# A change to a kernel

A Trainium2 kernel in raw Bass. Each change is traced through the code before it is run; then its result is given, and at the end why.

## The inputs

From the reference program:

~~~python
D_MODEL = 1024
BATCH = 1
SEQ = 512
DEPTH = 1
HG_WIDTH = D_MODEL // 2
HG_HEAD_DIM = 128
HG_HEADS = HG_WIDTH // HG_HEAD_DIM
ML_WIDTH = D_MODEL - HG_WIDTH
ML_V_DIM = 128
ML_HEADS = ML_WIDTH // ML_V_DIM
ML_QK_DIM = ML_V_DIM // 2
D_MIX = HG_WIDTH + ML_WIDTH
CONV_WIDTH = 4
D_FF = 2816
CHUNK = 64
EPS = 1e-6
SPLIT_SIZES = (HG_WIDTH, HG_WIDTH, HG_WIDTH, HG_WIDTH,
               ML_HEADS * ML_QK_DIM, ML_HEADS * ML_QK_DIM,
               ML_WIDTH, ML_WIDTH,
               ML_HEADS, ML_HEADS)
D_IN = 4 * HG_WIDTH + 2 * ML_HEADS * ML_QK_DIM + 2 * ML_WIDTH + 2 * ML_HEADS
DEPTH_2 = 2
MEM_LEN = 256
SGU_BLOCK = 128
A_GROUPS = 4
A_WIDTH = D_MODEL // 2
A_GROUP_DIM = A_WIDTH // A_GROUPS
POOL_WINDOWS = (2, 4, 8, 16)
B_WIDTH = D_MODEL // 2
B_GROUP_DIM = B_WIDTH // len(POOL_WINDOWS)
C_WIDTH = D_MODEL
CONV_K = 3
XATTN_HEADS = 4
XATTN_HEAD_DIM = D_MODEL // XATTN_HEADS
D_FF_2 = ((8 * D_MODEL // 3 + 127) // 128) * 128
FFN_CONV_K = 3
LN_EPS = 1e-5
def setup_inputs(seed=0):
    out = dict(first_inputs(seed))
    for name, value in second_inputs(seed + 1).items():
        if name != "x":
            out[name + "_2"] = value
    return out
def setup_inputs(seed=0):
    import zlib
    import numpy as np
    out = dict(_drawn_inputs(seed))
    spreads = {}
    factors = {'conv_b': 4.13,
     'sgu_ln_g_2': 6.784,
     'sgu_ln_b_2': 24.619,
     'sgu_b_2': 3.022,
     'ffn_conv_b_2': 8.0,
     'pool_scale_2': 3.492}
    for name, (base, spread) in spreads.items():
        noise = np.random.default_rng([zlib.crc32(name.encode()), seed]).standard_normal(out[name].shape)
        drawn = base * np.exp(spread * noise) if base else spread * noise
        out[name] = __import__('jax').numpy.asarray(drawn.astype(out[name].dtype))
    for name, factor in factors.items():
        out[name] = (out[name] * factor).astype(out[name].dtype)
    return out
~~~

## The kernel

This version passes the check below. Parts that the changes do not touch are left out, as marked.

~~~python
import concourse.bass as bass
from concourse import mybir
from contextlib import ExitStack
P = 128
T = 512
D = 1024
KD = D // P
FF = 2816
KF = FF // P
MEM = 256
NT = T // P
HEADS = 4
# ... lines 13 to 16 left out
SLOTS = 4
SEVEN0, SEVEN1 = 3, KF
SEVENS = [range(SEVEN0, SEVEN1)] * 4
# ... lines 20 to 36 left out
TURN0 = {n: NT * i for i, n in enumerate(["start"] + OUTS)}
RMS_FIRST = {n: NT * i for i, n in enumerate(["down0", "mixout", "down1"])}
RMS_SECOND = {n: NT * i for i, n in enumerate(["start", "down0", "mixout"])}
LN0 = {n: NT * i for i, n in enumerate(["about", "wo0", "down2", "cout", "wo1", "down3"])}
ROWS = ["down0", "mixout", "down1", "about", "wo0", "down2", "cout", "wo1", "down3"]
# ... lines 42 to 44 left out
for _name, _n in VECTORS:
    VCOL[_name] = _c
# ... lines 47 to 52 stand in the diff
    V, S, G = nc.vector, nc.scalar, nc.gpsimd
    ctx = ExitStack()
    with ctx:
        KB = 1024
        BASE = 1152
        X0 = 107 * KB
        slab = ctx.enter_context(nc.sbuf_tensor("slab", [P, 57040], f32))
        def at(name, shape, dt, off):
            return nc.alloc_sbuf_tensor_at(name, shape, dt, offset=BASE + int(off))
# ... lines 62 to 69 stand in the diff
        C0 = X0 + 112 * KB + 512
        ident = at("ident", [P, P], f32, C0)
        ones = at("ones", [P, P], f32, C0 + 512)
        vec = at("vec", [P, N_VEC], f32, C0 + 1024)
        C1 = C0 + 1024 + (N_VEC * 4 + 31) // 32 * 32
        small = at("small", [P, 8], f32, C1)
        eps6, eps5, one, primed, eps24 = (small[:, n:n + 1] for n in range(5))
        stat = at("stat", [P, NT, 8], f32, C1 + 32)
        bnl = at("bnl", [P, NT, 12], f32, C1 + 160)
        tri = at("tri", [P, 2, P], f32, C1 + 352)
        A0 = 0
        def arena(name, shape, dt, kb):
            return at(name, shape, dt, A0 + kb * KB)
        h32 = arena("h32", [P, KF, T], f32, 0)
        gate_t = [arena(f"gate_t{n}", [P, T], f32, kb) for n, kb in enumerate((44, 48))]
# ... lines 85 to 101 stand in the diff
        xn = arena("xn", [P, 2, D], f32, 8)
        junk = arena("junk", [P, D], f32, 16)
# ... lines 104 to 125 left out
        wg_hi = arena("wg_hi", [P, KD, P], f32r, 84)
        wg_lo = arena("wg_lo", [P, KD, P], f32r, 88)
# ... lines 128 to 149 left out
        PAD = 16
# ... lines 151 to 160 left out
        yc = arena("yc", [P, KD, T], f32, 8)
# ... lines 162 to 169 stand in the diff
        v_lo = arena("v_lo", [P, 2, D], f32r, 96.5)
        q_hi = arena("q_hi", [P, 4, T], f32r, 8.125)
        q_lo = arena("q_lo", [P, 4, T], f32r, 16.125)
        pe_at = arena("pe_at", [P, 2, NT, MEM], f32, 24.25)
# ... lines 174 to 182 left out
        w_loaded = [sem(f"w_loaded{s}") for s in range(SLOTS)]
        w_hi_done = sem("w_hi_done")
        w_split = sem("w_split")
        gemm_done = sem("gemm_done")
# ... lines 187 to 223 left out
        h_high = sem("h_high")
# ... lines 225 to 227 left out
        t_sum = sem("t_sum")
        t_high = sem("t_high")
        t_split = sem("t_split")
# ... lines 231 to 236 left out
        product_done = sem("product_done")
# ... lines 238 to 240 left out
        SIG = {n: sem(n) for n in """gate_rows_mm c_columns_mm mlstm_m_mm mlstm_scores_mm mlstm_num_mm mlstm_den cum_decay_mm
            rows_taken hgrn_taken hgate_in q_decayed mgate_raw
            keys_transposed rest_decay_mm state_add_mm level_scores_mm hgrn_out_mm attn_scores_mm probs_transposed
            attn_out_mm spatial_mm pool_mm mlstm_weight mlstm_square mlstm_rms gate_w_hi
            lb_sigmoid mconv_start mqk_ready f_row_log mlstm_v exp_neg_m
            mlstm_gate hgrn_input logf_ready cum_decay keys_fm rest_decay q_decay
# ... lines 247 to 291 left out
        UP_GEN = ("start", "mixout", "wo0", "wo1")
# ... lines 293 to 322 left out
        def stage(u):
            return slice(2 * (u % SLOTS), 2 * (u % SLOTS) + 2)
        def block_b(t, k, n):
            return t[:, 4 * k:4 * k + 4, n * 256:n * 256 + 256]
# ... lines 327 to 332 left out
            return t[:, :, :].rearrange("p h (n two c) -> p (h n) two c", two=2, c=hs)
# ... lines 334 to 342 stand in the diff
            return bank[:, b:b + 2, :].rearrange("p b (k c) -> p (b k) c", c=P)
        def turn_bank(name, t):
            return 4 + 2 * (t % 2) if name in ("about", "cout") else 2 * t
        block = ctx.enter_context(nc.Block())
        @block.sync
        def _(sp):
            def stream(phase, first=0, last=None):
                for u in range(first, UNITS[phase] if last is None else last):
                    g = U0[phase] + u
                    if g >= SLOTS:
                        sp.wait_ge(*unit_used(g - SLOTS))
                    sp.dma_start(raw[:, g % SLOTS, :], a["w_full"][g]).then_inc(w_loaded[g % SLOTS], 16)
            def gain_rows(stage, n=2):
                sp.dma_start(rows_ab[:, 0:n, :], a["rows"][ROWS.index(stage), :, 0:n, :]).then_inc(rows_in, 16)
# ... lines 357 to 369 left out
            sp.wait_ge(gemm_done, gemm_at("up0", SEVEN1 - 1))
# ... lines 371 to 383 left out
            sp.wait_ge(gemm_done, gemm_at("up1", SEVEN1 - 1))
# ... lines 385 to 402 left out
            sp.wait_ge(gemm_done, gemm_at("up2", SEVEN1 - 1))
# ... lines 404 to 406 left out
            sp.dma_start(mem_raw[:, :, :], a["mem"]).then_inc(mem_in, 16)
            stream("cin", 4, 8)
            sp.wait_ge(a_lo_tok, TURN0["down2"] + NT)
# ... lines 410 to 413 left out
            sp.wait_ge(a_lo_tok, TURN0["cout"] + NT)
# ... lines 415 to 419 left out
            sp.wait_ge(gemm_done, gemm_at("up3", SEVEN1 - 1))
# ... lines 421 to 431 left out
        def _(gp):
            def low_odd(gen, src, hi=a_hi, lo=a_lo):
                for k in (5, 7, 1, 3) if gen == "about" else (1, 3, 5, 7):
                    gp.wait_ge(a_hi_k, hi_at(gen, k))
                    G.tensor_tensor(lo[:, k, :], src(k), hi[:, k, :], ALU.subtract).then_inc(a_odd, 1)
            def rest_weight_sums(f, u):
                j, w = NTH_SEVEN[f, u], raw[:, (U0[f"up{f}"] + u) % SLOTS, :]
                s2, s4 = s23_raw[:, j % 2, 0:QS], s4_raw[:, j % 2, :]
                gp.wait_ge(first_sum, j + 1)
                at = list(SEVENS[f]).index(u)
                if at >= 2:
                    gp.wait_ge(gemm_done, gemm_at(f"up{f}", SEVENS[f][at - 2], 0))
                G.tensor_tensor(s2, w[:, 2 * QS:3 * QS], w[:, 0:QS], ALU.subtract).then_inc(second_sum, 1)
                gp.wait_ge(second_sum, j + 1)
                G.tensor_tensor(s4, w[:, QS:2 * QS], s2, ALU.subtract).then_inc(rest_sums, 1)
# ... lines 447 to 453 stand in the diff
                    rest_weight_sums(f, u)
            up(0)
            for l, hs in enumerate(LEVELS):
# ... lines 457 to 467 left out
                G.tensor_tensor(d[:, :, 0, :], mid, g[:, :, 0, :], ALU.subtract).then_inc(SIG["level_diff"], 1)
            gp.wait_ge(SIG["q_decay"], 1)
            gp.wait_ge(SIG["hgrn_input"], 6)
            G.tensor_tensor(q_dec[:, :, :], q_dec[:, :, :], q_fm[:, :, :], ALU.mult).then_inc(SIG["q_decayed"], 1)
            low_odd("mixout", lambda k: hgate[:, k, :] if k < HEADS else mgate[:, k - HEADS, :], m_hi, m_lo)
            up(1)
            low_odd("about", lambda k: ug[:, k, :] if k < 4 else pool[1][:, k - 4, PAD:PAD + T])
            low_odd("wo0", lambda k: o32[:, k % 2, :], o_hi, o_lo)
            up(2)
            low_odd("cout", lambda k: yc[:, k, :], y_hi, y_lo)
            low_odd("wo1", lambda k: o32[:, k % 2, :], o_hi, o_lo)
            up(3)
# ... lines 480 to 493 stand in the diff
                        last = mm(bank[:, b + m, cols], w[:, s, c0:c0 + P], act_in[:, k, cols],
                                  start=(k == 0 and j == 0), stop=(k == KD - 1 and j == 2))
                return last
            def feature_units(name, first, last):
                for u in range(first, last):
                    pe.wait_ge(w_split, U0[name] + u + 1)
                    bank_wait(name, u)
                    for m in range(2):
                        feature_tile(name, u, m, slice(0, T)).then_inc(gemm_done, 1)
            def product(b, weights, c0, moving, first):
                (w, low), (m_high, m_low) = weights, moving
                for k in range(KD // 2):
                    for i, (st, mv) in enumerate(((w, m_high), (low, m_high), (w, m_low))):
# ... lines 507 to 522 stand in the diff
                w = w_hi[:, s, :], w_lo[:, s, :]
                s23 = s23_hi[:, j % 2, :], s23_lo[:, j % 2, :]
                s4 = s4_hi[:, j % 2, :], s4_lo[:, j % 2, :]
                run_starts = first_of_run(f, u)
                pe.wait_ge(w_split, U0[name] + u + 1)
# ... lines 528 to 554 stand in the diff
                    if is_seven(f, u):
                        seven_unit(f, u)
# ... lines 557 to 559 left out
                    for m in range(2):
                        feature_tile(name, u, m, slice(0, T), up_bank(f, u)).then_inc(gemm_done, 1)
            def head_units(name, gen):
                early, late = slice(0, T // 2), slice(T // 2, T)
                pe.wait_ge(a_lo_tok, TURN0[gen] + 2)
# ... lines 565 to 575 left out
                turn(gen, 3)
                feature_tile(name, 1, 1, early)
                pe.wait_ge(a_lo_tok, TURN0[gen] + NT)
                for u in range(2):
                    for m in range(2):
                        feature_tile(name, u, m, late).then_inc(gemm_done, 1)
            def token_tile(name, u, t):
# ... lines 583 to 589 stand in the diff
            def token_units(name, first, last):
                for u in range(first, last):
                    pe.wait_ge(w_split, U0[name] + u + 1)
                    bank_wait(name, u)
                    for m in range(2):
                        token_tile(name, u, 2 * m)
                        token_tile(name, u, 2 * m + 1).then_inc(gemm_done, 1)
            def turn(gen, t):
                src = x if gen not in RMS_SECOND else xn
                row = t if gen not in RMS_SECOND else t % 2
                b = turn_bank(gen, t)
                pe.wait_ge(x_tok, TURN0[gen] + t + 1)
                if gen in ("about", "cout"):
                    pe.wait_ge(y_taken, Y0[gen] + NT)
                    if t >= 2:
                        pe.wait_ge(a_lo_tok, TURN0[gen] + t - 1)
# ... lines 606 to 608 left out
            def rows_part(name, u, t, acts, k_of, first, last):
                s = (U0[name] + u) % SLOTS
                hi, lo = acts
                for r in range(2):
                    k = k_of(u) + r
                    for n in range(2):
                        c0 = r * D + n * T
                        for j, (w, act_in) in enumerate(((w_hi, hi), (w_lo, hi), (w_hi, lo))):
                            done = mm(bank[:, 2 * t + n, :], act_in[:, k, tok(t)], w[:, s, c0:c0 + T],
                                      start=(first and r == 0 and j == 0), stop=(last and r == 1 and j == 2))
                return done
# ... lines 620 to 626 stand in the diff
                    for t in (0, 1, 3, 2):
                        if u == 0 and t == 0:
# ... lines 629 to 646 left out
                    part(n - 1, t).then_inc(y_done, 1)
                if name == "down3":
# ... lines 649 to 654 stand in the diff
                        for r in range(2):
                            for j, (w, act_in) in enumerate(((w_hi, h_hi), (w_lo, h_hi), (w_hi, h_lo))):
                                c0 = r * D + half * T
                                last = mm(bank[:, 2 * t + half, :], act_in[:, 2 * (u % SLOTS) + r, tok(t)], w[:, s, c0:c0 + T],
                                          start=False, stop=(u == n - 1 and r == 1 and j == 2))
                    last.then_inc(half_done if half == 0 else y_done, 1)
            def mix_out(name):
# ... lines 662 to 669 stand in the diff
                    pe.wait_ge(a_hi_k, hi_at(name, k + 1))
                    pe.wait_ge(*low_at(name, k))
                    pe.wait_ge(*low_at(name, k + 1))
                order = (2, 3, 0, 1) if name == "cout" else (0, 1, 2, 3)
                for n, half in enumerate((order[:2], order[2:])):
                    for u in range(2):
                        if n == 0:
                            ready(u)
                        for t in half:
                            if u == 0 and t == half[0]:
                                if name == "cout" and n == 1:
                                    pe.wait_ge(*freed("cin", 11))
                                elif name == "about":
                                    pe.wait_ge(*(freed("ab", 5) if n == 0 else (SIG["ab_ya"], 4)))
# ... lines 684 to 696 left out
            def piece(u, m):
                if m == 0:
                    pe.wait_ge(w_split, U0["mixin"] + u + 1)
                    bank_wait("mixin", u)
                if u in (2, 3, 8, 9):
                    token_tile("mixin", u, 2 * m)
                    token_tile("mixin", u, 2 * m + 1).then_inc(gemm_done, 1)
                else:
                    feature_tile("mixin", u, m, slice(0, T)).then_inc(gemm_done, 1)
            def mlstm_rows():
# ... lines 707 to 713 stand in the diff
            def mlstm_columns():
                pe.wait_ge(SIG["exp_neg_m"], 1)
                pe.wait_ge(SIG["c_row"], 1)
                pe.wait_ge(*freed("mixin", 9))
# ... lines 718 to 821 left out
            def mixer():
# ... lines 823 to 825 left out
                    token_tile("mixin", u, 0)
                    if u:
                        turn("down0", 3)
                    token_tile("mixin", u, 1)
# ... lines 830 to 834 left out
                        last = token_tile("mixin", u, t)
# ... lines 836 to 895 left out
                pe.wait_ge(*freed("mixin", 12))
                pe.wait_ge(*freed("mixin", 13))
# ... lines 898 to 922 left out
                part(3, 3).then_inc(y_done, 1)
# ... lines 924 to 929 stand in the diff
                pe.wait_ge(w_split, U0[phase] + u + 1)
                bank_wait(phase, u)
                for m in range(2):
                    for k in range(KD):
                        for j, (w, src) in enumerate(((w_hi, mem_hi), (w_hi, mem_lo), (w_lo, mem_hi))):
# ... lines 935 to 941 left out
                    last.then_inc(gemm_done, 1)
            def attention(layer):
                qn, wn = f"q{layer}", f"wo{layer}"
                a0 = 4 * layer
                def queries(u, m):
# ... lines 947 to 952 left out
                    feature_tile(qn, u, m, slice(0, T), 0).then_inc(gemm_done, 1)
# ... lines 954 to 1086 left out
        def _(act):
# ... lines 1088 to 1093 left out
            def split_upto(g):
                for u in range(split_to[0], min(g + 1, N_UNITS)):
                    act.wait_ge(w_loaded[u % SLOTS], 16 * (u // SLOTS + 1))
                    if unit_of(u) is not None:
                        act.wait_ge(first_sum, unit_of(u) + 1)
                    S.activation(w_hi[:, u % SLOTS, :], raw[:, u % SLOTS, :], ACT.Copy).then_inc(w_hi_done, 1)
# ... lines 1100 to 1120 left out
            def take_turned(gen, t):
                act.wait_ge(turned, TURN0[gen] + t + 1)
                S.activation(high_of(gen)[:, :, tok(t)], pair(turn_bank(gen, t)), ACT.Copy).then_inc(a_hi_tok, 1)
            def high_sums(f, u):
# ... lines 1125 to 1128 left out
                S.activation(s4_hi[:, j % 2, :], s4_raw[:, j % 2, :], ACT.Copy).then_inc(s_high, 1)
            def copy_a11b11(f, u):
                act.wait_ge(*hidden_at(f, u - 2))
                act.wait_ge(*product_at(f, u, "A11 B11"))
                S.activation(gate_t[u % 2][:, 0:256], bank[:, up_bank(f, u), 0:256], ACT.Copy).then_inc(copied, 1)
            def copy_s1t1(f, u):
                act.wait_ge(*product_at(f, u, "S1 T1"))
                S.activation(h32[:, u, 256:512], bank[:, up_bank(f, u) + 1, 0:256], ACT.Copy).then_inc(copied, 1)
            def copy_u(f, u):
                act.wait_ge(*product_at(f, u, "S2 T2"))
                S.activation(gate_t[u % 2][:, 256:512], bank[:, up_bank(f, u), 0:256], ACT.Copy).then_inc(copied, 1)
# ... lines 1140 to 1146 stand in the diff
                vc = VCOL["ffn_conv_w_2"] + 3 * KF * (f - 2)
                vb = VCOL["ffn_conv_b_2"] + KF * (f - 2)
                for n in range(KF):
# ... lines 1150 to 1157 left out
                    else:
                        act.wait_ge(gemm_done, gemm_at(name, n, 0))
# ... lines 1160 to 1177 left out
                    if n < 2:
# ... lines 1179 to 1185 stand in the diff
                        hidden_high(f, n - KF + 2)
# ... lines 1187 to 1299 left out
            def hgrn_input(u):
                act.wait_ge(gemm_done, gemm_at("mixin", u))
                if u < 2:
                    ins = S.activation(sigm[:, u, :, :], tokens(u), ACT.Sigmoid)
                elif u < 4:
                    ins = S.activation(v_tm[:, :, (u - 2) * 256:(u - 1) * 256], tokens(u), ACT.Copy)
                else:
                    ins = S.activation(q_fm[:, 2 * u - 8:2 * u - 6, :], bank[:, 2 * (u % 2):2 * (u % 2) + 2, :], ACT.Silu)
# ... lines 1308 to 1457 left out
            ab = U0["ab"]
            split_upto(ab + 3)
            for u in (0, 1):
                act.wait_ge(gemm_done, gemm_at("ab", u))
                S.activation(pool[0][:, 2 * u:2 * u + 2, PAD:PAD + T], bank[:, 2 * u:2 * u + 2, :],
                             ACT.Copy).then_inc(SIG["pool_in"], 1)
            for u in (2, 3):
                split_upto(ab + u + 2)
                b = 2 * (u % 2)
                act.wait_ge(gemm_done, gemm_at("ab", u))
# ... lines 1468 to 1470 left out
            act.wait_ge(SIG["sgu_stats"], 4)
# ... lines 1472 to 1478 stand in the diff
                S.activation(ug[:, 2 * (u - 4):2 * (u - 4) + 2, :], bank[:, 2 * (u % 2):2 * (u % 2) + 2, :],
                             ACT.Gelu_apprx_tanh).then_inc(SIG["sgu_u"], 1)
            for k in (4, 5, 6, 7, 0, 1, 2, 3):
                act.wait_ge(*((SIG["ab_ya"], k + 1) if k < 4 else (SIG["ab_yb"], k - 3)))
                src = ug[:, k, :] if k < 4 else pool[1][:, k - 4, PAD:PAD + T]
                S.activation(a_hi[:, k, :], src, ACT.Copy).then_inc(a_hi_k, 1)
            for layer in range(2):
                if layer == 1:
                    ci, cw = U0["cin"], VCOL["c_conv_w_2"]
                    for u in range(12):
                        split_upto(ci + u + 2)
                        if 1 <= u <= 8:
                            act.wait_ge(SIG["c_product"], u)
                            S.activation(yc[:, u - 1, :], ch[:, (u - 1) % 2, :], ACT.Copy,
                                         scale=vec[:, cw + 15 + u:cw + 16 + u]).then_inc(SIG["c_conv_start"], 1)
                        if u < 8:
                            b = 2 * (u % 2)
                            act.wait_ge(gemm_done, gemm_at("cin", u, 0))
                            if u >= 2:
                                act.wait_ge(SIG["c_product"], u - 2 + 1)
# ... lines 1499 to 1505 stand in the diff
                                S.activation(y_hi[:, k, :], yc[:, k, :], ACT.Copy).then_inc(a_hi_k, 1)
                end = ("about", "cout")[layer]
                kv = U0[f"kv{layer}"]
                def mem_out(u):
                    act.wait_ge(gemm_done, gemm_at(f"kv{layer}", u))
                    S.activation(kv_part(u, k_hi, v_hi), bank[:, 2 * (u % 2):2 * (u % 2) + 2, 0:MEM], ACT.Copy).then_inc(SIG["mem_kv"], 1)
# ... lines 1512 to 1520 left out
                q0 = U0[f"q{layer}"]
                w0 = U0[f"wo{layer}"]
                def queries_out(u, m):
                    act.wait_ge(gemm_done, gemm_at(f"q{layer}", u, m))
                    if u >= 2:
                        act.wait_ge(SIG["attn_scores_mm"], 4 * layer + u - 1)
                    S.activation(q_hi[:, 2 * (u % 2) + m, :], bank[:, m, :], ACT.Copy).then_inc(SIG["attn_q"], 1)
# ... lines 1528 to 1537 left out
                def transposed(g):
                    act.wait_ge(SIG["probs_transposed"], 4 * layer + g + 1)
                    S.activation(p_hi[:, g % 2, :, :], bank[:, 6:8, :], ACT.Copy).then_inc(SIG["probs_t"], 1)
                def out_high(g):
                    act.wait_ge(SIG["attn_o32"], 4 * layer + g + 1)
                    for d in range(2):
                        S.activation(o_hi[:, 2 * g + d, :], o32[:, d, :], ACT.Copy).then_inc(a_hi_k, 1)
# ... lines 1545 to 1574 left out
        def _(dve):
# ... lines 1576 to 1625 left out
            def last_ln(name):
                t = NT - 1
                halves = slice(0, T), slice(T, D)
                for n, cols in enumerate(halves):
                    dve.wait_ge(*((y_done, Y0[name] + NT) if n else (half_done, 1)))
                    link(V.scalar_tensor_tensor(x[:, t, cols], x[:, t, cols], ALPHA, bank[:, 2 * t + n, :], ALU.mult, ALU.add))
                    ins = V.bn_stats(bnl[:, t, 6 * n:6 * n + 6], x[:, t, cols])
# ... lines 1633 to 1635 left out
                for cols in halves:
                    ins = V.scalar_tensor_tensor(ln_u[:, t % 2, cols], x[:, t, cols], stat[:, t, 0:1], rows_ab[:, 0, cols],
# ... lines 1638 to 1644 left out
            def low_turned(gen, t):
                dve.wait_ge(a_hi_tok, TURN0[gen] + t + 1)
                V.tensor_tensor(low_of(gen)[:, :, tok(t)], pair(turn_bank(gen, t)), high_of(gen)[:, :, tok(t)],
                                ALU.subtract).then_inc(a_lo_tok, 1)
            def token_sums(f, which):
                def late(k):
                    return bank[:, 4 + k:8:2, :].rearrange("p t (k c) -> p t k c", c=P)
# ... lines 1652 to 1659 stand in the diff
                elif which == 2:
                    dve.wait_ge(t_sum, 3 * f + 1)
                    V.tensor_tensor(t2, late(1), t1, ALU.subtract).then_inc(t2_sum, 1)
                else:
                    dve.wait_ge(t2_sum, f + 1)
                    V.tensor_tensor(t4, b(1, 0)[0], t2, ALU.subtract).then_inc(t_step, 1)
            def first_weight_sum(f, u):
                g = U0[f"up{f}"] + u
                w = raw[:, g % SLOTS, :]
                dve.wait_ge(w_loaded[g % SLOTS], 16 * (g // SLOTS + 1))
                V.tensor_tensor(w[:, 2 * QS:3 * QS], w[:, 2 * QS:3 * QS], w[:, 3 * QS:4 * QS],
                                ALU.add).then_inc(first_sum, 1)
            def third_weight_sum(f, u):
                j, w = NTH_SEVEN[f, u], raw[:, (U0[f"up{f}"] + u) % SLOTS, :]
                dve.wait_ge(second_sum, j + 1)
                V.tensor_tensor(s23_raw[:, j % 2, QS:2 * QS], w[:, 3 * QS:4 * QS], s23_raw[:, j % 2, 0:QS],
                                ALU.subtract).then_inc(third_sum, 1)
            def low_sums(f, u):
                j = NTH_SEVEN[f, u]
                dve.wait_ge(s_high, j + 1)
                V.tensor_tensor(s23_lo[:, j % 2, :], s23_raw[:, j % 2, :], s23_hi[:, j % 2, :], ALU.subtract)
                V.tensor_tensor(s4_lo[:, j % 2, :], s4_raw[:, j % 2, :], s4_hi[:, j % 2, :],
                                ALU.subtract).then_inc(s_split, 1)
            def low_tokens(f, ks):
                for k in ks:
                    dve.wait_ge(t2_sum, f + 1)
                    if k == 1:
                        dve.wait_ge(t_step, 3 * f + 3)
# ... lines 1688 to 1697 stand in the diff
                dve.wait_ge(*copied_at(f, u, "A11 B11"))
# ... lines 1699 to 1705 left out
            def c22(f, u):
                late, b = h32[:, u, 256:512], up_bank(f, u)
                dve.wait_ge(*copied_at(f, u, "S1 T1"))
                dve.wait_ge(gemm_done, gemm_at(f"up{f}", u, 0))
                V.tensor_tensor(late, late, bank[:, b, 0:256], ALU.add).then_inc(results, 1)
            def up(f):
# ... lines 1712 to 1714 left out
                dve.wait_ge(a_lo_tok, TURN0[UP_GEN[f]] + NT)
# ... lines 1716 to 1912 left out
            for u in range(2):
                dve.wait_ge(SIG["hgrn_input"], u + 1)
                cols = slice(u * 256, (u + 1) * 256)
                s4 = sigm[:, u, :, :]
# ... lines 1917 to 1930 left out
            def conv_taps(t):
                dve.wait_ge(SIG["mconv_start"], t + 1)
                for tap in (1, 2, 3):
                    ins = V.scalar_tensor_tensor(mqk[:, t, tap:T], bank[:, t, 0:T - tap],
# ... lines 1935 to 1946 left out
            def take_scores(l):
# ... lines 1948 to 1950 left out
                if l == 0:
                    ins = V.copy_predicated(scores[:, :, :].rearrange("p h (n c) -> p (h n) c", c=P),
                                            masks[:, l:l + 1, :].broadcast_to([P, HEADS * NT, P]),
                                            bank[:, 4:8, :].rearrange("p h (n c) -> p (h n) c", c=P))
                else:
                    hs = LEVELS[l - 1]
                    later = masks[:, l, :].rearrange("p (b two c) -> p b two c", two=2, c=hs)[:, :, 1, :]
                    ins = V.copy_predicated(
# ... lines 1959 to 1965 left out
            for n in (1, 2):
                for h in range(HEADS):
                    ins = V.scalar_tensor_tensor(states[:, n, h, :], states[:, n - 1, h, :],
# ... lines 1969 to 2011 left out
            for n in range(NT):
                dve.wait_ge(SIG["hgrn_square"], n + 1)
                ins = V.tensor_reduce(hcol[:, n, :], squares[:, n, :].rearrange("p (h v) -> p h v", h=HEADS), AX.X, ALU.add)
# ... lines 2015 to 2078 left out
            ab = U0["ab"]
            split_upto(ab + 3)
            for n in range(3):
                ins = V.memset(pool[n][:, :, 0:PAD], 0.0)
# ... lines 2083 to 2086 left out
            for g in range(4):
# ... lines 2088 to 2096 left out
                V.scalar_tensor_tensor(pool[2][:, g, rest], src[:, g, rest], 1.0 / (2 << g), pool[0][:, g, rest],
                                       ALU.mult, ALU.subtract).then_inc(SIG["pooled"], 1)
# ... lines 2099 to 2107 left out
            for t in range(NT):
                ins = V.tensor_scalar(gv[:, t, :], gv[:, t, :], mv4[:, t, 0:1], rs4[:, t:t + 1], ALU.subtract, ALU.mult)
            link(ins)
            link(V.tensor_tensor(gv[:, :, :], gv[:, :, :], ab_rows[:, 0:1, :].broadcast_to([P, NT, T]), ALU.mult))
            V.memset(ws_t[64:128, :, 0:64], 0.0)
            V.tensor_tensor(gv[:, :, :], gv[:, :, :], ab_rows[:, 1:2, :].broadcast_to([P, NT, T]),
# ... lines 2114 to 2120 stand in the diff
                c0 = VCOL["pool_scale_2"] + g
                V.tensor_scalar(pool[1][:, g, PAD:PAD + T], bank[:, 4 + g, :], vec[:, c0:c0 + 1], None,
                                ALU.mult).then_inc(SIG["ab_yb"], 1)
            low_parts("about", lambda k: pool[1][:, k - 4, PAD:PAD + T], (4, 6))
# ... lines 2125 to 2132 left out
            for layer in range(2):
                if layer == 1:
                    ci, cw = U0["cin"], VCOL["c_conv_w_2"]
                    for u in range(12):
                        split_upto(ci + u + 2)
                        b = 2 * (u % 2)
                        if u < 8:
                            dve.wait_ge(SIG["c_gate"], u + 1)
                            dve.wait_ge(gemm_done, gemm_at("cin", u))
# ... lines 2142 to 2149 left out
                        else:
                            j = 2 * (u - 8)
                            dve.wait_ge(gemm_done, gemm_at("cin", u))
                            V.tensor_tensor(yc[:, j:j + 2, :], yc[:, j:j + 2, :], bank[:, b:b + 2, :],
                                            ALU.mult).then_inc(SIG["c_y"], 1)
# ... lines 2155 to 2161 stand in the diff
                split_upto(kv + 1)
# ... lines 2163 to 2166 left out
                for u in range(8):
                    split_upto(kv + u + 2)
                    dve.wait_ge(SIG["mem_kv"], 8 * layer + u + 1)
                    V.tensor_tensor(kv_part(u, k_lo, v_lo), bank[:, 2 * (u % 2):2 * (u % 2) + 2, 0:MEM],
                                    kv_part(u, k_hi, v_hi), ALU.subtract).then_inc(SIG["mem_low"], 1)
                    if u < NT:
                        low_turned(end, u)
                q0 = U0[f"q{layer}"]
# ... lines 2175 to 2197 left out
                def query_low(u, m):
                    dve.wait_ge(SIG["attn_q"], 8 * layer + 2 * u + m + 1)
                    c = 2 * (u % 2) + m
                    V.tensor_tensor(q_lo[:, c, :], bank[:, m, :], q_hi[:, c, :], ALU.subtract).then_inc(SIG["q_low"], 1)
                def probs_low(g):
                    dve.wait_ge(SIG["probs_t"], 4 * layer + g + 1)
                    V.tensor_tensor(p_lo[:, g % 2, :, :], bank[:, 6:8, :], p_hi[:, g % 2, :, :],
                                    ALU.subtract).then_inc(SIG["probs_low"], 1)
# ... lines 2206 to 2244 left out
def kernel(**inputs):
# ... lines 2246 to 2248 left out
    def tiles(w, order):
        n = w.shape[1] // P
        w = w.reshape(KD, P, n, P).transpose(2, 1, 0, 3)[np.asarray(order)]
        return w.reshape(len(order) // 2, 2, P, KD * P).transpose(0, 2, 1, 3).reshape(-1, P, FULL)
# ... lines 2253 to 2262 left out
    mix, ab, cin = i["w_mix_in"][0], i["ab_w_in_2"][0], i["c_w_in_2"][0]
# ... lines 2264 to 2271 left out
    for layer in range(2):
# ... lines 2273 to 2289 left out
    for layer in range(2):
# ... lines 2291 to 2320 left out
~~~

## The check

Each version is built for the chip and then run in the instruction-level simulator with its race detector on. The run must end, and the outputs must be finite and agree with the reference within bounds. A version can fail by a data race, a semaphore race, a deadlock, NaN or inf, wrong values, a read of memory that it has not written, or a refusal by the build. The simulator fills memory that was never written with NaN and refuses most reads of bytes that still belong to an earlier tile.

## Change 1, to the kernel above

~~~diff
--- before.py
+++ after.py
@@ -47,6 +47,12 @@
     _c += _n
 N_VEC = _c
 GEN = {n: KD * i for i, n in enumerate(["mixout", "about", "wo0", "cout", "wo1"])}
+ACTS_AT = {"start": 64, "down0": 256, "mixout": 128, "down1": 192, "about": 384, "wo0": 256, "down2": 256, "cout": 64, "wo1": 320}
+T_AT = (64, 128, 256, 320)
+H_AT = (64, 128, 256, 192)
+MEM_AT = (256, 128)
+ACTS_OF = {"up0": "start", "mixin": "down0", "up1": "mixout", "ab": "down1", "q0": "about", "up2": "wo0", "cin": "down2",
+           "q1": "cout", "up3": "wo1"}
 def build(nc, a):
     f32, f32r, u32 = mybir.dt.float32, mybir.dt.float32r, mybir.dt.uint32
     ACT, ALU, AX = mybir.ActivationFunctionType, mybir.AluOpType, mybir.AxisListType
@@ -62,8 +68,8 @@
         x = at("x", [P, NT, D], f32, X0)
         a_hi = at("a_hi", [P, KD, T], f32r, X0 + 16 * KB)
         a_lo = at("a_lo", [P, KD, T], f32r, X0 + 32 * KB)
-        u_hi = at("u_hi", [P, KD, T], f32r, X0 + 16 * KB + 192)
-        u_lo = at("u_lo", [P, KD, T], f32r, X0 + 32 * KB + 192)
+        acts = {gen: tuple(at(f"{part}_{gen}", [P, KD, T], f32r, X0 + (16 + 16 * n) * KB + off) for n, part in enumerate(("hi", "lo")))
+                for gen, off in ACTS_AT.items()}
         raw = at("raw", [P, SLOTS, FULL], f32, X0 + 48 * KB + 512)
         w_lo = at("w_lo", [P, SLOTS, FULL], f32r, X0 + 48 * KB + 512)
         w_hi = at("w_hi", [P, SLOTS, FULL], f32r, X0 + 80 * KB + 512)
@@ -85,17 +91,17 @@
         gate_f = arena("gate_f", [P, T], f32, 46)
         QT = KD // 2 * (T // 2)
         QS = KD // 2 * P
-        t_hi = arena("t_hi", [P, 4, KD // 2, T // 2], f32r, 50.1875)
-        t_raw = arena("t_raw", [P, 4, KD // 2, T // 2], f32, 66.1875)
-        t_lo = arena("t_lo", [P, 4, KD // 2, T // 2], f32r, 66.1875)
+        t_his = [arena(f"t_hi{f}", [P, 4, KD // 2, T // 2], f32r, 50 + T_AT[f] / KB) for f in range(4)]
+        t_raws = [arena(f"t_raw{f}", [P, 4, KD // 2, T // 2], f32, 66 + T_AT[f] / KB) for f in range(4)]
+        t_los = [arena(f"t_lo{f}", [P, 4, KD // 2, T // 2], f32r, 66 + T_AT[f] / KB) for f in range(4)]
         s23_raw = arena("s23_raw", [P, 2, 2 * QS], f32, 82.5)
         s23_lo = arena("s23_lo", [P, 2, 2 * QS], f32r, 82.5)
         s23_hi = arena("s23_hi", [P, 2, 2 * QS], f32r, 90.5)
         s4_raw = arena("s4_raw", [P, 2, QS], f32, 98.5)
         s4_lo = arena("s4_lo", [P, 2, QS], f32r, 98.5)
         s4_hi = arena("s4_hi", [P, 2, QS], f32r, 102.5)
-        h_hi = arena("h_hi", [P, 2 * SLOTS, T], f32r, 50.5)
-        h_lo = arena("h_lo", [P, 2 * SLOTS, T], f32r, 66.5)
+        h_his = [arena(f"h_hi{f}", [P, 2 * SLOTS, T], f32r, 50.5 - H_AT[f] / KB) for f in range(4)]
+        h_los = [arena(f"h_lo{f}", [P, 2 * SLOTS, T], f32r, 66.5 - H_AT[f] / KB) for f in range(4)]
         rows_ab = arena("rows_ab", [P, 2, D], f32, 88.3125)
         ln_u = arena("ln_u", [P, 2, D], f32, 96.3125)
         res = arena("res", [P, 2, D], f32, 0)
@@ -162,8 +168,8 @@
         y_hi = arena("y_hi", [P, KD, T], f32r, 24)
         y_lo = arena("y_lo", [P, KD, T], f32r, 40)
         mem_raw = arena("mem_raw", [P, KD, MEM], f32, 56)
-        mem_hi = arena("mem_hi", [P, KD, MEM], f32r, 64.3125)
-        mem_lo = arena("mem_lo", [P, KD, MEM], f32r, 72.3125)
+        mem_his = [arena(f"mem_hi{n}", [P, KD, MEM], f32r, 64 + MEM_AT[n] / KB) for n in range(2)]
+        mem_los = [arena(f"mem_lo{n}", [P, KD, MEM], f32r, 72 + MEM_AT[n] / KB) for n in range(2)]
         k_hi = arena("k_hi", [P, KD, MEM], f32r, 80.3125)
         k_lo = arena("k_lo", [P, KD, MEM], f32r, 55.8125)
         v_hi = arena("v_hi", [P, 2, D], f32r, 0)
@@ -334,9 +340,9 @@
         def kv_part(u, k, v):
             return k[:, 2 * u:2 * u + 2, :] if u < 4 else v[:, :, (u - 4) * 256:(u - 3) * 256]
         def high_of(gen):
-            return u_hi if gen in UP_GEN else a_hi
+            return acts[gen][0]
         def low_of(gen):
-            return u_lo if gen in UP_GEN else a_lo
+            return acts[gen][1]
         def tok(t):
             return slice(t * P, (t + 1) * P)
         def pair(b):
@@ -447,7 +453,7 @@
             def token_sums(f):
                 for i, (n, low, op) in enumerate(((0, (0, 0), ALU.subtract), (2, (0, 1), ALU.subtract), (3, (1, 0), ALU.add))):
                     gp.wait_ge(t_step, 3 * f + i + 1)
-                    G.tensor_tensor(t_raw[:, n, :, :], t_raw[:, n, :, :], block_b(u_lo, *low), op).then_inc(t_sum, 1)
+                    G.tensor_tensor(t_raws[f][:, n, :, :], t_raws[f][:, n, :, :], block_b(low_of(UP_GEN[f]), *low), op).then_inc(t_sum, 1)
             def up(f):
                 token_sums(f)
                 for u in SEVENS[f]:
@@ -480,14 +486,16 @@
         @block.tensor
         def _(pe):
             mm = nc.tensor.matmul
-            PARTS = ((w_hi, a_hi), (w_lo, a_hi), (w_hi, a_lo))
+            def parts_of(name):
+                hi, lo = acts[ACTS_OF[name]]
+                return (w_hi, hi), (w_lo, hi), (w_hi, lo)
             def bank_wait(name, u):
                 if u >= 2:
                     pe.wait_ge(*freed(name, u - 2))
             def feature_tile(name, u, m, cols, b=None):
                 s = (U0[name] + u) % SLOTS
                 b = 2 * (u % 2) if b is None else b
-                parts = ((w_hi, u_hi), (w_lo, u_hi), (w_hi, u_lo)) if name.startswith("up") else PARTS
+                parts = parts_of(name)
                 for k in range(KD):
                     for j, (w, act_in) in enumerate(parts):
                         c0 = (m * KD + k) * P
@@ -507,16 +515,17 @@
                         done = mm(bank[:, b, 0:256], st[:, c0 + k * P:c0 + k * P + P], mv[:, k, :],
                                   start=(first and k == 0 and i == 0), stop=(k == KD // 2 - 1 and i == 2), skip_group_check=True)
                 return done
-            def b_block(k, n):
-                return block_b(u_hi, k, n), block_b(u_lo, k, n)
-            def t_block(n):
-                return t_hi[:, n - 1, :, :], t_lo[:, n - 1, :, :]
+            def b_block(f, k, n):
+                hi, lo = acts[UP_GEN[f]]
+                return block_b(hi, k, n), block_b(lo, k, n)
+            def t_block(f, n):
+                return t_his[f][:, n - 1, :, :], t_los[f][:, n - 1, :, :]
             def fourth_product(f, u):
                 s, b = (U0[f"up{f}"] + u) % SLOTS, up_bank(f, u)
                 if u == SEVEN0:
                     pe.wait_ge(t_split, 4 * f + 4)
                 pe.wait_ge(*c22_at(f, u))
-                product(b, (w_hi[:, s, :], w_lo[:, s, :]), 3 * QS, t_block(4), False).then_inc(gemm_done, 1)
+                product(b, (w_hi[:, s, :], w_lo[:, s, :]), 3 * QS, t_block(f, 4), False).then_inc(gemm_done, 1)
             def seven_unit(f, u):
                 name = f"up{f}"
                 j, s, b = NTH_SEVEN[f, u], (U0[name] + u) % SLOTS, up_bank(f, u)
@@ -528,27 +537,27 @@
                 bank_wait(name, u)
                 if u == SEVEN0:
                     pe.wait_ge(t2_sum, f + 1)
-                product(b, w, 0, b_block(0, 0), True).then_inc(product_done, 1)
+                product(b, w, 0, b_block(f, 0, 0), True).then_inc(product_done, 1)
                 if u == SEVEN0:
                     pe.wait_ge(t_split, 4 * f + 1)
-                product(b + 1, w, 2 * QS, t_block(1), True).then_inc(product_done, 1)
+                product(b + 1, w, 2 * QS, t_block(f, 1), True).then_inc(product_done, 1)
                 if run_starts:
-                    product(b + 2, w, QS, b_block(1, 0), True).then_inc(product_done, 1)
+                    product(b + 2, w, QS, b_block(f, 1, 0), True).then_inc(product_done, 1)
                 else:
                     fourth_product(f, u - 1)
                 pe.wait_ge(s_split, j + 1)
                 if u == SEVEN0:
                     pe.wait_ge(t_split, 4 * f + 2)
                 pe.wait_ge(*copied_at(f, u, "A11 B11"))
-                product(b, s23, 0, t_block(2), False).then_inc(product_done, 1)
+                product(b, s23, 0, t_block(f, 2), False).then_inc(product_done, 1)
                 pe.wait_ge(*copied_at(f, u, "S1 T1"))
-                product(b + 1, s4, 0, b_block(1, 1), False).then_inc(product_done, 1)
+                product(b + 1, s4, 0, b_block(f, 1, 1), False).then_inc(product_done, 1)
                 if not run_starts:
-                    product(b + 2, w, QS, b_block(1, 0), True).then_inc(product_done, 1)
+                    product(b + 2, w, QS, b_block(f, 1, 0), True).then_inc(product_done, 1)
                 if u == SEVEN0:
                     pe.wait_ge(t_split, 4 * f + 3)
                 pe.wait_ge(*copied_at(f, u, "U"))
-                product(b, s23, QS, t_block(3), False).then_inc(gemm_done, 1)
+                product(b, s23, QS, t_block(f, 3), False).then_inc(gemm_done, 1)
             def up_units(f):
                 name = f"up{f}"
                 for u in range(2, KF):
@@ -583,7 +592,7 @@
                 s, b = (U0[name] + u) % SLOTS, 2 * (u % 2) + t // 2
                 c0 = (t % 2) * 256
                 for k in range(KD):
-                    for j, (w, act_in) in enumerate(PARTS):
+                    for j, (w, act_in) in enumerate(parts_of(name)):
                         last = mm(bank[:, b, c0:c0 + 256], act_in[:, k, tok(t)], w[:, s, k * 256:k * 256 + 256],
                                   start=(k == 0 and j == 0), stop=(k == KD - 1 and j == 2))
                 return last
@@ -620,7 +629,7 @@
             def down(name, f):
                 n = UNITS[name]
                 def part(u, t):
-                    return rows_part(name, u, t, (h_hi, h_lo), lambda u: 2 * (u % SLOTS), u == 0, u == n - 1)
+                    return rows_part(name, u, t, (h_his[f], h_los[f]), lambda u: 2 * (u % SLOTS), u == 0, u == n - 1)
                 for u in range(n - 3):
                     pe.wait_ge(w_split, U0[name] + u + 1)
                     pe.wait_ge(h_split, n * f + u + 1)
@@ -649,6 +658,7 @@
                     last_tile(name)
             def last_tile(name):
                 n, t = UNITS[name], NT - 1
+                h_hi, h_lo = h_his[3], h_los[3]
                 for half in range(2):
                     for u in range(n - 3, n):
                         s = (U0[name] + u) % SLOTS
@@ -662,8 +672,8 @@
                 def k_of(u):
                     return (2 * u + HEADS) % KD if name == "about" else 2 * u
                 def part(u, t):
-                    acts = (y_hi, y_lo) if name == "cout" else (a_hi, a_lo)
-                    return rows_part(name, u, t, acts, k_of, u == 0, u == 3)
+                    ins = (y_hi, y_lo) if name == "cout" else (a_hi, a_lo)
+                    return rows_part(name, u, t, ins, k_of, u == 0, u == 3)
                 def ready(u):
                     pe.wait_ge(w_split, U0[name] + u + 1)
                     k = k_of(u)
@@ -707,7 +717,7 @@
                 pe.wait_ge(SIG["gate_w_lo"], 1)
                 pe.wait_ge(*freed("mixin", 6))
                 for k in range(KD):
-                    for j, (w, act_in) in enumerate(((wg_hi, a_hi), (wg_hi, a_lo), (wg_lo, a_hi))):
+                    for j, (w, act_in) in enumerate(((wg_hi, high_of("down0")), (wg_hi, low_of("down0")), (wg_lo, high_of("down0")))):
                         last = mm(bank[:, 0, :], w[:, k, :], act_in[:, k, :],
                                   start=(k == 0 and j == 0), stop=(k == KD - 1 and j == 2))
                 last.then_inc(SIG["gate_rows_mm"], 1)
@@ -924,6 +934,7 @@
             def memory_unit(phase, u):
                 s, b = (U0[phase] + u) % SLOTS, 2 * (u % 2)
                 layer = int(phase[-1])
+                mem_hi, mem_lo = mem_his[layer], mem_los[layer]
                 if u == 0:
                     pe.wait_ge(SIG["mem_lo_done"], layer + 1)
                     pe.wait_ge(y_taken, Y0[("about", "cout")[layer]] + 2)
@@ -1140,7 +1151,7 @@
             def hidden_high(f, u):
                 act.wait_ge(*hidden_at(f, 2 * u + 1))
                 act.wait_ge(*stage_free(f, u))
-                S.activation(h_hi[:, stage(u), :], h32[:, 2 * u:2 * u + 2, :], ACT.Copy).then_inc(h_high, 1)
+                S.activation(h_his[f][:, stage(u), :], h32[:, 2 * u:2 * u + 2, :], ACT.Copy).then_inc(h_high, 1)
             def up(f):
                 conv = f >= 2
                 name = f"up{f}"
@@ -1179,7 +1190,7 @@
                         for i in (2 * n, 2 * n + 1):
                             k = (0, 2, 1, 3)[i]
                             act.wait_ge(*((t2_sum, f + 1) if k == 1 else (t_sum, 3 * f + (1, None, 2, 3)[k])))
-                            S.activation(t_hi[:, k, :, :], t_raw[:, k, :, :], ACT.Copy).then_inc(t_high, 1)
+                            S.activation(t_his[f][:, k, :, :], t_raws[f][:, k, :, :], ACT.Copy).then_inc(t_high, 1)
                     if is_seven(f, n + 1):
                         copy_u(f, n + 1)
                     if n >= KF - 2:
@@ -1472,7 +1483,7 @@
             S.activation(rs4[:, :], mv4[:, :, 1], ACT.Sqrt, bias=eps5).then_inc(SIG["sgu_std"], 1)
             split_upto(ab + 6)
             act.wait_ge(mem_in, 16)
-            S.activation(mem_hi[:, :, :], mem_raw[:, :, :], ACT.Copy).then_inc(SIG["mem_hi_done"], 1)
+            S.activation(mem_his[0][:, :, :], mem_raw[:, :, :], ACT.Copy).then_inc(SIG["mem_hi_done"], 1)
             for u in (4, 5):
                 split_upto(ab + u + 2)
                 act.wait_ge(gemm_done, gemm_at("ab", u))
@@ -1499,7 +1510,7 @@
                             S.activation(cc[:, u % 2, :], bank[:, b, :], ACT.Copy).then_inc(SIG["c_gate"], 1)
                         if u == 9:
                             act.wait_ge(mem_in, 32)
-                            S.activation(mem_hi[:, :, :], mem_raw[:, :, :], ACT.Copy).then_inc(SIG["mem_hi_done"], 1)
+                            S.activation(mem_his[1][:, :, :], mem_raw[:, :, :], ACT.Copy).then_inc(SIG["mem_hi_done"], 1)
                         if u >= 8:
                             act.wait_ge(SIG["c_y"], u - 7)
                             for k in (2 * u - 16, 2 * u - 15):
@@ -1652,8 +1663,8 @@
                 def tiles(t):
                     return t.rearrange("p k (t c) -> p t k c", c=P)
                 def b(k, n):
-                    return tiles(block_b(u_hi, k, n)), tiles(block_b(u_lo, k, n))
-                t1, t2, t3, t4 = (tiles(t_raw[:, n, :, :]) for n in range(4))
+                    return tuple(tiles(block_b(part, k, n)) for part in acts[UP_GEN[f]])
+                t1, t2, t3, t4 = (tiles(t_raws[f][:, n, :, :]) for n in range(4))
                 if which == 1 or which == 3:
                     dst, k, high = (t1, 0, b(0, 0)[0]) if which == 1 else (t3, 1, b(0, 1)[0])
                     V.tensor_tensor(dst, late(k), high, ALU.subtract).then_inc(t_step, 1)
@@ -1688,10 +1699,10 @@
                     else:
                         dve.wait_ge(t_sum, 3 * f + (1, None, 2, 3)[k])
                     dve.wait_ge(t_high, 4 * f + (1, 3, 2, 4)[k])
-                    V.tensor_tensor(t_lo[:, k, :, :], t_raw[:, k, :, :], t_hi[:, k, :, :], ALU.subtract).then_inc(t_split, 1)
+                    V.tensor_tensor(t_los[f][:, k, :, :], t_raws[f][:, k, :, :], t_his[f][:, k, :, :], ALU.subtract).then_inc(t_split, 1)
             def hidden_low(f, u):
                 dve.wait_ge(h_high, UNITS["down0"] * f + u + 1)
-                V.tensor_tensor(h_lo[:, stage(u), :], h32[:, 2 * u:2 * u + 2, :], h_hi[:, stage(u), :],
+                V.tensor_tensor(h_los[f][:, stage(u), :], h32[:, 2 * u:2 * u + 2, :], h_his[f][:, stage(u), :],
                                 ALU.subtract).then_inc(h_split, 1)
             def c11(f, u):
                 early, b = gate_t[u % 2][:, 0:256], up_bank(f, u)
@@ -2114,7 +2125,7 @@
                             ALU.add).then_inc(SIG["sgu_v_ready"], 1)
             split_upto(ab + 6)
             dve.wait_ge(SIG["mem_hi_done"], 1)
-            V.tensor_tensor(mem_lo[:, :, :], mem_raw[:, :, :], mem_hi[:, :, :], ALU.subtract).then_inc(SIG["mem_lo_done"], 1)
+            V.tensor_tensor(mem_los[0][:, :, :], mem_raw[:, :, :], mem_his[0][:, :, :], ALU.subtract).then_inc(SIG["mem_lo_done"], 1)
             split_upto(ab + 7)
             for g in range(4):
                 dve.wait_ge(SIG["pool_mm"], g + 1)
@@ -2155,7 +2166,7 @@
                             low_parts("cout", lambda k: yc[:, k, :], (j,), y_hi, y_lo)
                         if u == 10:
                             dve.wait_ge(SIG["mem_hi_done"], 2)
-                            V.tensor_tensor(mem_lo[:, :, :], mem_raw[:, :, :], mem_hi[:, :, :],
+                            V.tensor_tensor(mem_los[1][:, :, :], mem_raw[:, :, :], mem_his[1][:, :, :],
                                             ALU.subtract).then_inc(SIG["mem_lo_done"], 1)
                 end = ("about", "cout")[layer]
                 kv = U0[f"kv{layer}"]
~~~

### Trace

1. The diff in order.
- Constants: `ACTS_AT`, `T_AT`, `H_AT`, `MEM_AT` (byte offsets) and `ACTS_OF` (phase to generation).
- `u_hi`/`u_lo` become `acts[gen]`, nine pairs around X0+16K and X0+32K.
- `t_*`, `h_*` become four tensors each, indexed by f; `mem_hi`/`mem_lo` become two each.
- `high_of`/`low_of` return `acts[gen]`.
- gp `token_sums`: `t_raws[f]`, `low_of(UP_GEN[f])`.
- PE: `parts_of(name)`, `b_block(f,..)`, `t_block(f,..)`, `h_his[f]`, `last_tile`, `ins` in `mix_out`, gate rows, `memory_unit`.
- ACT and DVE: the same renames in the high and low halves.
- No semaphore, wait, bank or shape is altered.

2. Bounds of the `acts` pairs. Each half is 8·512·4 = 16384 bytes. hi spans X0+16K+off to X0+32K+off; lo starts exactly at X0+32K+off and ends at X0+48K+off. The largest off is 384 and `raw` starts at X0+48K+512, so there is no overlap. The smallest is 64 and `x` ends at X0+16K. Closed by `raw = at(..., X0 + 48 * KB + 512)`.

3. Bounds of `t_*`. One tensor is 4·4·256·4 = 16 KB. f=0: 50K+64 to 66K+64, raw/lo from there to 82K+64. f=3: 50K+320 to 66K+320, then to 82K+320. `gate_t[1]` ends at 50K and `s23_raw` starts at 82K+512. Clear on both sides.

4. Bounds of `h_*`. 50.5K minus H_AT gives 50K+448, +384, +256, +320. hi ends where lo starts (66K plus the same number), and lo ends by 82K+448, below `s23_raw`. Clear.

5. Bounds of `mem_*`. Each is 8·256·4 = 8 KB. n=0: 64K+256, 72K+256, ending 80K+256; n=1: 64K+128, 72K+128, ending 80K+128. `mem_raw` ends at 64K, `k_lo` at 63.8125K, and `k_hi` starts at 80.3125K (80K+320). Disjoint. The newly covered bytes 64K+128 to 64K+320 could meet a tensor whose allocation is left out (the pool tensors, for example); that is not shown.

6. Alignment. Every offset is a multiple of 64 bytes, so `int(off)` is exact and the fp32 operand start is a multiple of 4, as the Trainium skill's SBUF page on operand start alignment requires. Names such as `hi_start`, `t_raw0` and `h_lo3` are distinct.

7. Does every consumer read the generation its producer wrote? `take_turned(gen, t)` writes `high_of(gen)`, `low_turned` writes `low_of(gen)`. Consumers: up0 start, mixin down0, up1 mixout, ab down1, q0 about, up2 wo0, cin down2, q1 cout, up3 wo1. This agrees with `UP_GEN = ("start", "mixout", "wo0", "wo1")` and with `end = ("about", "cout")[layer]`. The Strassen reads use `acts[UP_GEN[f]]` in PE, DVE and gp alike. `mlstm_rows` uses down0, the generation of mixin. Nine phases are keys; kv units use `memory_unit`, which does not call `parts_of`. Closed for the printed lines.

8. Is the "about" input still coherent? ACT writes `a_hi[:, k, :]` for k = 4..7, 0..3; gp `low_odd` keeps defaults `a_hi`, `a_lo`; `mix_out` reads `(a_hi, a_lo)` for about. All stay at offset 0. The output of that stage goes to `acts["about"]` at +384.

9. Is there a race from that offset? Token t of `acts["about"]` spans 384+512t to 896+512t in each k row, so turned token 1 lands on token 2 of `a_hi`, which the second half of `mix_out` reads. For k=7 the tail reaches into `a_lo` row 0 as well. Before, token t wrote only token t. What orders it: `turn` has `pe.wait_ge(y_taken, Y0[gen] + NT)` for about and cout, for every t. All four results taken implies all the about matmuls had completed. ACT writes only after `turned`, and DVE only after `a_hi_tok`. For t=0, 1 and 3 alike the wait covers all reads. Closed by that line.

10. May `a_hi[:, 4, :]` be written while PE still reads `acts["down1"]` (+192) for ab? The ACT loop `for u in (4, 5)` waits `gemm_at("ab", u)`, that is ab unit 5, before the k loop. The Trainium skill's TensorE page says matmuls complete in program order, so units 0 to 5 are finished. gp and DVE low parts hang on `a_hi_k` in gp's printed line; the DVE helper is left out.

11. Generation against generation. acts["down0"] at +256 overlays acts["start"] at +64 in the next token's columns. Down0 results need all 11 hidden pairs, hence every up0 product, before any `x_tok`. The same holds for down1 over mixout and down2 over wo0. For down3 no new turn follows. Inside one generation, `head_units` reads tokens 0 and 1 while tokens 2 and 3 are written; both use one base, so columns stay disjoint.

12. mixout, wo0 and wo1 move from +192 to +128, +256 and +320. Their matmul inputs `m_hi` and `o_hi` are allocated in left-out lines. `o_hi` is written by `out_high(g)` for each head; whether later queries still read `acts["about"]` then, and where `m_hi` sits, cannot be settled from the print.

13. h over t inside one f. At n = 20 ACT calls `hidden_high(f, 0)` and writes 4 KB. f=0: 50K+448 to 54K+448 covers t_hi blocks 0 and 1 (block 1 starts at 54K+64). Before: 50K+512 to 54K+512 over blocks starting at 50K+192 and 54K+192, the same two blocks. f=1: 384 against 128, the same pair. f=2 and f=3: bases equal (256/256, 320/320), so only block 0, fewer than before. Stage 3 reaches t_lo block 0 for f=0 as it did earlier, and stops short of it for f=2. The guard is `act.wait_ge(*stage_free(f, u))`; its body is left out, but the set of tiles it must protect is not enlarged.

14. Split of high and low. gp, DVE and ACT all use `t_raws[f]`; `t_los[f]` shares the base of `t_raws[f]`, so the in-place subtraction keeps exact overlap. `h_los[f]` is read by `down(name, f)` with the same f, and `last_tile` takes index 3, reached only under `if name == "down3"`. Memory: ACT writes index 0 after mem_in 16 and index 1 after 32; `memory_unit` takes `layer`. All bytes are written under the name that reads them.

15. Python scoping. `ins` in `mix_out` avoids hiding `acts`; `rows_part` has its own parameter `acts`. `b(k, n)` returns a two-tuple, indexed `[0]` as before. `h_hi` and `h_lo` are defined locally in `last_tile`. All printed uses of the removed names are converted; `u_hi` remains in no printed line.

16. Weighing. No fault appears in the printed lines. The riskiest new access is the shifted write of `acts["about"]` across token boundaries of `a_hi`, closed by the `y_taken` wait for `Y0[gen] + NT`. The residual risk is in unprinted neighbours: the bytes just below 64.3125K, and where `m_hi` and `o_hi` lie. The forecast is that the version passes.

Verdict before the run: it passes the check (chance of passing: 83 in 100).

### Result

The version passed the check. It also gave the right result on a Trainium2 chip.

## Why change 1 passed

A near version read memory that it had not written, or went out of bounds:

~~~text
RuntimeError: Attempt to read data for sbuf tensor t_hi3_87 (id: 45) accessed memory that's potentially conflicting with
  - h_lo3_109 (line 67, 
~~~

From that version to this one:

~~~diff
--- before.py
+++ after.py
@@ -50,5 +50,5 @@
 ACTS_AT = {"start": 64, "down0": 256, "mixout": 128, "down1": 192, "about": 384, "wo0": 256, "down2": 256, "cout": 64, "wo1": 320}
 T_AT = (64, 128, 256, 320)
-H_AT = (64, 128, 192, 320)
+H_AT = (64, 128, 256, 192)
 MEM_AT = (256, 128)
 ACTS_OF = {"up0": "start", "mixin": "down0", "up1": "mixout", "ab": "down1", "q0": "about", "up2": "wo0", "cin": "down2",
~~~

One of the tightest places is the seam between `t_hi3` and `h_lo3`. `t_his[3]` runs from 50K+320 to 66K+320, and `h_los[3]` starts at 66.5K-192, which is 66K+320. They touch without sharing a byte.

Since `t_hi` ends at 66K+`T_AT[f]` and `h_lo` starts at 66K+512-`H_AT[f]`, the rule from the code is `T_AT[f]` + `H_AT[f]` at most 512. The sums are 128, 256, 512 and 512.

The near version's `H_AT` of (64, 128, 192, 320) gives 640 for f=3. There `h_lo3` began at 66K+192, over the last 128 bytes of `t_hi3`, which belong to the block `t_block(f, 4)`. The message names exactly these two tensors on a read of `t_hi3`. The reader is likely `fourth_product(3, 21)`: `hidden_low(3, 0)` waits only for `h_high`, whose `hidden_high(f, 0)` is called at n=20, before unit 21 has finished.

The kernel before the change had `t_hi` ending at 66K+192 and `h_lo` starting at 66K+512, 320 bytes clear.

The other seams also hold. The `acts` pairs end by X0+48K+384, below `raw`. The shifted writes of `acts["about"]` wait for `y_taken` at `Y0[gen] + NT`.

The trace in hindsight. The forecast was right. Step 13 came nearest to the deciding point: for f=3 it found "bases equal" at 320/320, which with step 4 (hi ends where lo starts) and step 3 puts the start of `h_lo3` at the end of `t_hi3`, 66K+320. No step states that seam, and step 16 ranked the `acts["about"]` shift as riskiest instead.

Steps 5, 12 and 13 left doubts on unprinted lines: the tensors below 64K+320, the places of `m_hi` and `o_hi`, and the body of `stage_free`. The simulator pass and the right chip result show that none of these broke this version; they do not show which line protects each.

To carry over. When aliased tensors in a hand-placed arena get separate offsets per generation, add up each pair that is live together, end of one against start of the other, for every index: here `T_AT[f]` + `H_AT[f]` must not exceed 512.
